# A change to a kernel

A Trainium2 kernel in Tile. Each change is traced through the code before it is run; then its result is given, and at the end why.

## The inputs

From the reference program:

~~~python
D_MODEL = 1024
BATCH = 1
SEQ = 1024
DEPTH = 1
GRID_W = 64
CTX_LEN = 256
LRU_WIDTH = 1280
LRU_BLOCKS = 16
LRU_BLOCK = LRU_WIDTH // LRU_BLOCKS
LRU_CONV = 4
LRU_C = 8.0
RWKV_HEAD = 64
RWKV_WIDTH = 1024
RWKV_HEADS = RWKV_WIDTH // RWKV_HEAD
LORA_W = 64
LORA_A = 64
LORA_G = 160
RWKV_IN = 3 * RWKV_WIDTH + 2 * LORA_W + 2 * LORA_A + LORA_G
N_IN = 2 * LRU_WIDTH + RWKV_IN + 2 * D_MODEL
D_FF = ((8 * D_MODEL // 3 + 255) // 256) * 256
RMS_EPS = 1e-6
GN_EPS = 64e-5
L2_EPS = 1e-12
kernel_name = 'hybrid_rglru_rwkv7_prefix_block'
~~~

The reference program's inputs, by name, type and shape:

~~~text
x: float32 [1, 1024, 1024]
c: float32 [1, 1024]
ctx: float32 [1, 256, 1024]
c_ctx: float32 [1024]
norm_mix_g: float32 [1, 1024]
norm_ffn_g: float32 [1, 1024]
w_mod: float32 [1, 1024, 6144]
b_mod: float32 [1, 6144]
w_in: float32 [1, 1024, 8096]
lru_conv_w: float32 [1, 2, 4, 1280]
lru_conv_b: float32 [1, 2, 1280]
lru_wa: float32 [1, 2, 16, 80, 80]
lru_ba: float32 [1, 2, 1280]
lru_wx: float32 [1, 2, 16, 80, 80]
lru_bx: float32 [1, 2, 1280]
lru_lambda: float32 [1, 2, 1280]
w_o_lru: float32 [1, 1280, 1024]
rwkv_mu: float32 [1, 2, 3488]
rwkv_w0: float32 [1, 2, 1024]
rwkv_w2: float32 [1, 2, 64, 1024]
rwkv_a0: float32 [1, 2, 1024]
rwkv_a2: float32 [1, 2, 64, 1024]
rwkv_g2: float32 [1, 160, 1024]
rwkv_k_k: float32 [1, 1024]
rwkv_k_a: float32 [1, 1024]
rwkv_r_k: float32 [1, 16, 64]
rwkv_ln_g: float32 [1, 1024]
rwkv_ln_b: float32 [1, 1024]
w_o_rwkv: float32 [1, 1024, 1024]
w_out: float32 [1, 1024, 1024]
w_ffn_in: float32 [1, 1024, 5632]
w_ffn_out: float32 [1, 2816, 1024]
norm_final_g: float32 [1024]
~~~

## The kernel

This version passes the check below. Parts that the changes do not touch are left out, as marked.

~~~python
import math
from contextlib import ExitStack
import concourse.bass as bass
import concourse.tile as tile
from concourse import mybir
from concourse._compat import with_exitstack
F32 = mybir.dt.float32
F32R = mybir.dt.float32r
AF = mybir.ActivationFunctionType
ALU = mybir.AluOpType
AX = mybir.AxisListType
PSUM = bass.MemoryType.PSUM
DRAM = bass.MemoryType.DRAM
P = 128
D = 1024
KD = D // P
SEQ = 1024
CTX = 256
T = SEQ + CTX
GRID_W = 64
ROWS = SEQ // GRID_W
LRU = 1280
LBLK = 16
LB = 80
NH = 16
NU = 2 * NH
NSTEP = T // 32
DFF = 2816
KF = DFF // P
LORA_G2 = 32
C0 = math.exp(-0.5)
NEGC0 = -C0
RMS_EPS = 1e-6
GN_EPS = 64e-5
L2_EPS = 1e-12
SEGS = ((0, 512), (512, 512), (1024, 256))
UX0, UY0, R0, K0, V0, WD0, AD0, GD0, GL0, GR0 = 0, 10, 20, 28, 36, 44, 45, 46, 47, 55
NOSYNC = mybir.DependencyInfo(mybir.DependencyClass.NoSync, mybir.DependencyReason.DATA)
class Ctx:
    act_last = None
    def act(self, *a, **b):
        ins = self.nc.scalar.activation(*a, **b).ins
        if self.act_last is not None:
            self.tc.add_manual_dep(ins, self.act_last, NOSYNC, reason="table order")
        self.act_last = ins.name
def bcast(ap, axis, n):
    a = ap.unsqueeze(axis)
    shape = list(a.shape)
    shape[axis] = n
    return a.to_broadcast(shape)
def split(nc, hi, lo, src, eng=None):
    if eng is None:
        nc.scalar.copy(hi, src)
    else:
        eng.tensor_copy(hi, src)
    nc.vector.tensor_tensor(lo, src, hi.bitcast(F32), ALU.subtract)
def load_split(k, src, n, tag):
    nc = k.nc
    raw = k.wpool.tile([P, n], F32, name="wraw_" + tag, tag="wraw", bufs=k.wbufs[0])
    nc.sync.dma_start(raw, src)
    hi = k.wpool.tile([P, n], F32R, name="whi_" + tag, tag="whi", bufs=k.wbufs[1])
    lo = k.wpool.tile([P, n], F32R, name="wlo_" + tag, tag="wlo", bufs=k.wbufs[1])
    split(nc, hi, lo, raw)
    return hi, lo
def mm3(nc, out, wh, wl, xh, xl, first, last):
    nc.tensor.matmul(out, wh, xh, start=first, stop=False)
    nc.tensor.matmul(out, wh, xl, start=False, stop=False)
    nc.tensor.matmul(out, wl, xh, start=False, stop=last)
def rstd_all(k, pool, psum, src, n, tag, bufs=2):
    nc = k.nc
    sq = pool.tile([P, KD, n], F32, name="sq_" + tag, tag="sq", bufs=bufs)
    nc.scalar.activation(sq, src, AF.Square)
    ss = psum.tile([P, 512], F32, name="ss_" + tag, tag="ss", bufs=2)
    for kk in range(KD):
        nc.tensor.matmul(ss[:, 0:n], k.ones, sq[:, kk], start=(kk == 0), stop=(kk == KD - 1))
    rt = pool.tile([P, n], F32, name="rt_" + tag, tag="rt", bufs=2)
    nc.scalar.activation(rt, ss[:, 0:n], AF.Sqrt, bias=k.eps_rms, scale=1.0 / D)
    rs = pool.tile([P, n], F32, name="rs_" + tag, tag="rstd", bufs=5)
    nc.vector.reciprocal(rs, rt)
    return rs
def modulated(k, pool, src, rs, n, gs, sh, hi, lo, tag):
    nc = k.nc
    for kk in range(KD):
        t = pool.tile([P, n], F32, name=f"mt_{tag}_{kk}", tag="mt", bufs=4)
        nc.vector.scalar_tensor_tensor(t, src[:, kk], gs[:, kk:kk + 1], rs, ALU.mult, ALU.mult)
        nc.scalar.activation(hi[:, kk], t, AF.Identity, bias=sh[:, kk:kk + 1])
        nc.vector.scalar_tensor_tensor(lo[:, kk], t, sh[:, kk:kk + 1], hi[:, kk].bitcast(F32), ALU.add, ALU.subtract)
def adaln_pe(k, pool, psum, t, cs):
    nc = k.nc
    wm = pool.tile([P, 2, D], F32, name=f"wm{t}", tag="wm", bufs=2)
    nc.sync.dma_start(wm, k.A["w_mod"][t:t + 2].rearrange("t p f -> p t f"))
    ps = psum.tile([P, 2, 2], F32, name=f"psmod{t}", tag="psmod", bufs=2)
    for i in range(2):
        for kk in range(KD):
            nc.tensor.matmul(ps[:, i], wm[:, i, kk * P:(kk + 1) * P], k.csil[:, kk], start=(kk == 0), stop=(kk == KD - 1))
    nc.vector.tensor_tensor(k.modv[:, t:t + 2], ps, bcast(k.bmod[:, t:t + 2], 2, 2), ALU.add)
def adaln_dve(k, pool, csb, t, cs, n=2):
    nc = k.nc
    wm = pool.tile([P, n, D], F32, name=f"wmt{t}", tag="wmt", bufs=2 if n > 1 else 1)
    nc.sync.dma_start(wm, k.A["w_modT"][t - 8:t - 8 + n].rearrange("t p f -> p t f"))
    for i in range(n):
        for c in cs:
            scr = wm[:, i]
            if c < len(cs) - 1:
                scr = pool.tile([P, D], F32, name=f"scr{t}_{i}_{c}", tag="scr", bufs=1)
            nc.vector.scalar_tensor_tensor(scr, wm[:, i], 1.0, csb[:, c], ALU.mult, ALU.mult, accum_out=k.modv[:, t + i, c:c + 1])
    for c in cs:
        nc.vector.tensor_tensor(k.modv[:, t:t + n, c], k.modv[:, t:t + n, c], k.bmod[:, t:t + n], ALU.add)
def silu_rows(k, pool, n):
    csb = pool.tile([P, n, D], F32, name="csb")
    k.nc.sync.dma_start(csb, bcast(k.A["c_rows"][0:n], 0, P))
    k.nc.scalar.activation(csb, csb, AF.Silu)
    return csb
def small(k, name, shape, pool=None):
    t = (pool or k.cpool).tile(shape, F32, name="c_" + name)
    k.nc.sync.dma_start(t, k.A[name])
    return t
def phase0(k):
    nc, A = k.nc, k.A
# ... lines 120 to 122 left out
    k.ident = small(k, "ident", [P, P])
    k.gffn = small(k, "norm_ffn_g", [P, KD])
    k.gfin = small(k, "norm_final_g", [P, KD])
    k.ones = k.cpool.tile([P, P], F32, name="ones")
    nc.gpsimd.memset(k.ones, 1.0)
    k.eps_rms = k.cpool.tile([P, 1], F32, name="eps_rms")
    nc.gpsimd.memset(k.eps_rms, RMS_EPS)
    k.csil = k.cpool.tile([P, KD, 2], F32, name="csil")
    nc.scalar.activation(k.csil, cc, AF.Silu)
    k.modv = k.cpool.tile([P, 48, 2], F32, name="modv")
def phase0_h(k):
    nc, A = k.nc, k.A
    with k.tc.tile_pool(name="p0", bufs=1) as pool, k.tc.tile_pool(name="ps0", bufs=1, space=PSUM) as ps:
        csb = silu_rows(k, pool, 2)
        xs, rs = [], []
        for s in range(5):
            xt = pool.tile([P, KD, 256], F32, name=f"xt{s}")
# ... lines 140 to 146 left out
        gs = k.cpool.tile([P, 2, KD], F32, name="gs_mix")
        sh = k.cpool.tile([P, 2, KD], F32, name="sh_mix")
# ... lines 149 to 154 left out
def inproj(k, m, ps, has_ctx, mt=P, src=None):
    nc = k.nc
    src = k.A["w_in"][m] if src is None else src
    outs = [(ps.tile([P, 512], F32, name=f"pin{m}_{c}", tag="in", bufs=k.inbufs)[0:mt, 0:w], c, w) for c, w in SEGS[0:3 if has_ctx else 2]]
    for f in range(2):
        n = KD // 2 * mt
        raw = k.wpool.tile([P, n], F32, name=f"wraw{m}_{f}", tag="wraw", bufs=2)
        nc.sync.dma_start(raw, src[:, f * n:(f + 1) * n])
        hi = k.wpool.tile([P, n], F32R, name=f"whi{m}_{f}", tag="whi", bufs=2)
        lo = k.wpool.tile([P, n], F32R, name=f"wlo{m}_{f}", tag="wlo", bufs=2)
# ... lines 165 to 171 left out
def phase_ux(k):
    nc = k.nc
    k.inbufs = 3
    with k.tc.tile_pool(name="pux", bufs=1) as pool, k.tc.tile_pool(name="psux", bufs=2, space=PSUM) as ps, \
            k.tc.tile_pool(name="pl1", bufs=1) as k.lpool1, k.tc.tile_pool(name="plru", bufs=4) as lp:
# ... lines 177 to 180 left out
        for m in range(10):
            outs = inproj(k, UX0 + m, ps, True)
            u = pool.tile([P, T], F32, name=f"ux{m}", tag="ux")
# ... lines 184 to 191 left out
        fill = plain(k, pool, ps)
# ... lines 193 to 202 left out
        for _ in bg:
            pass
NFILL = 12
def plain(k, pool, ps, start=0):
    jobs = [(UY0 + i, k.uy_d, i) for i in range(10)]
    jobs += [(GL0 + i, k.gl_d, i) for i in range(8)] + [(GR0 + i, k.gr_d, i) for i in range(8)]
    for m, dst, i in jobs[start:]:
        for o, c, w in inproj(k, m, ps, False):
            u = pool.tile([P, 512], F32, name=f"ev{m}_{c}", tag="ev", bufs=1)
            k.nc.scalar.copy(u, o)
            k.nc.sync.dma_start(dst[i * P:(i + 1) * P, c:c + w], u)
        yield
def prio_next(k, g, off):
    with k.tc.high_priority(offset=off):
        next(g, None)
def lru_consts(k):
# ... lines 219 to 225 left out
    w = [k.lpool1.tile(n, F32, name=f"lt{i}") for i in range(5)]
# ... lines 227 to 239 left out
    k.cpos = k.lpool1.tile(n, F32, name="cpos")
    nc.vector.scalar_tensor_tensor(k.cpos, p, 2.0, ab, ALU.mult, ALU.add)
    nc.vector.tensor_scalar(k.cpos, k.cpos, 8.0, None, ALU.mult)
    k.cneg = k.lpool1.tile(n, F32, name="cneg")
    nc.vector.tensor_scalar(k.cneg, k.cpos, -1.0, None, ALU.mult)
UPAD = 3 + CTX + 3 + SEQ + 3
UQ = CTX + 3 + SEQ
LGB = (3, 4, 4, 6)
def lru_blocks(k, pool, ps):
    nc = k.nc
    ups = [k.lpool1.tile([LB, UPAD], F32, name=f"upad{i}") for i in range(2)]
# ... lines 251 to 254 left out
    def load(n):
        up = ups[n % 2]
        rows = slice(n * LB, (n + 1) * LB)
        nc.sync.dma_start(up[:, 3:3 + CTX], k.ux_d[rows, SEQ:T])
        nc.sync.dma_start(up[:, 6 + CTX:6 + CTX + SEQ], k.ux_d[rows, 0:SEQ])
        gw = pool.tile([LB, 2, 2, LB], F32, name=f"gw{n}", tag="gw", bufs=2)
        nc.sync.dma_start(gw, k.A["lru_w"][n])
        return up, gw
    def conv(n):
        up, gw = load(n)
        out = []
        for d in range(2):
            xc = pool.tile([LB, UQ], F32, name=f"lxc{n}_{d}", tag="lxc", bufs=LGB[3])
            tap = lambda j: up[:, j:j + UQ] if d == 0 else up[:, 6 - j:6 - j + UQ]
            nc.scalar.activation(xc, tap(3), AF.Identity, bias=k.lcb[:, n, d:d + 1], scale=k.lcw[:, n, d, 3:4])
            for j in range(3):
                nc.vector.scalar_tensor_tensor(xc, tap(j), k.lcw[:, n, d, j:j + 1], xc, ALU.mult, ALU.add)
            out.append([xc, gw])
        return out
# ... lines 274 to 278 left out
    for n in range(LBLK + 1):
# ... lines 280 to 283 left out
        if n < LBLK:
            gw = cur[0][1]
            sc = lambda v, d: v[:, n, d:d + 1]
            st = lambda nm, d, b: pool.tile([LB, UQ], F32, name=f"{nm}{n}_{d}", tag=nm, bufs=b)
            cur = [[cur[d][0], st("lg0", d, LGB[0]), st("lg1", d, LGB[1]), st("la", d, LGB[2])] for d in range(2)]
            for d in range(2):
                for g in range(2):
                    t = cur[d][1 + g]
                    for o, w in ((0, 1024), (1024, UQ - 1024)):
                        pg = ps.tile([LB, 1024], F32, name=f"pg{n}_{d}_{g}_{o}", tag="pg", bufs=2)
# ... lines 294 to 329 left out
def shift(k, pool, outs, m, mt, tag, bufs=1):
    nc = k.nc
    n = T if len(outs) == 3 else SEQ
    z = pool.tile([mt, n], F32, name=f"z{m}", tag=tag, bufs=bufs)
# ... lines 334 to 343 left out
def mu_consts(k):
    nc = k.nc
    k.mu = small(k, "mu", [P, 27, 2], k.hpool)
    k.mu2 = small(k, "mu2", [LORA_G2, 2], k.hpool)
    for n, mu, sh in (("cmu", k.mu, [P, 27]), ("cmu2", k.mu2, [LORA_G2, 1])):
        c = k.hpool.tile(sh, F32, name=n)
        flat = mu if len(mu.shape) == 3 else bcast(mu, 1, 1)
        nc.vector.tensor_reduce(c, flat, AX.X, ALU.add)
        nc.vector.tensor_scalar(c, c, -1.0, 1.0, ALU.mult, ALU.add)
        setattr(k, n, c)
def a2_consts(k):
    nc = k.nc
    k.blk2 = small(k, "blk2", [P, 2], k.c2pool)
    k.rkblk = small(k, "rkblk", [P, KD, 2], k.c2pool)
    k.kk_k = small(k, "rwkv_k_k", [P, KD], k.c2pool)
    k.ka = small(k, "rwkv_k_a", [P, KD], k.c2pool)
    k.ka1 = k.c2pool.tile([P, KD], F32, name="ka1")
    nc.vector.tensor_scalar(k.ka1, k.ka, -1.0, 1.0, ALU.mult, ALU.add)
    k.w0 = small(k, "rwkv_w0", [P, 2, KD], k.c2pool)
    k.a0 = small(k, "rwkv_a0", [P, 2, KD], k.c2pool)
def kk_norm(k, pool, ps, zk, j):
    nc = k.nc
    ss = ps.tile([P, 10, 2], F32, name=f"kss{j}", tag="aux")
    for o, n in SEGS:
        sq = pool.tile([P, 512], F32, name=f"ksq{j}_{o}", tag="ksq", bufs=2)
# ... lines 369 to 371 left out
    rt = pool.tile([P, 10, 2], F32, name=f"krt{j}", tag="krt", bufs=1)
    nc.scalar.activation(rt, ss, AF.Sqrt)
    nc.vector.tensor_scalar(rt, rt, L2_EPS, None, ALU.max)
    rr = pool.tile([P, 10, 2], F32, name=f"krr{j}", tag="krr", bufs=1)
    nc.vector.reciprocal(rr, rt)
    kk = pool.tile([P, T], F32, name=f"kk{j}", tag="kk", bufs=2)
    for o, n in SEGS:
        rx = pool.tile([P, 4, 2, 64], F32, name=f"krx{j}_{o}", tag="ksq", bufs=2)
        nc.scalar.copy(rx[:, 0:n // P], bcast(rr[:, o // P:o // P + n // P], 3, 64))
        pb = ps.tile([P, 512], F32, name=f"kpb{j}_{o}", tag="aux")
# ... lines 382 to 385 left out
def v_rows(k, pool, ps, zv, j):
    nc = k.nc
    for o, n in SEGS:
        nt = n // P
        vt = pool.tile([P, 4, P], F32, name=f"vt{j}_{o}", tag="vt")
        pv = ps.tile([P, 4, P], F32, name=f"pv{j}_{o}", tag="aux", bufs=1)
        for t in range(nt):
            nc.tensor.transpose(pv[:, t], zv[:, o + t * P:o + (t + 1) * P], k.ident)
        nc.scalar.copy(vt[:, 0:nt], pv[:, 0:nt])
        nc.sync.dma_start(k.v_d.rearrange("(t p) c -> p t c", p=P)[:, o // P:o // P + nt, j * P:(j + 1) * P], vt[:, 0:nt])
def step_of(d, c):
    lat = SEQ // 32
    c = c + 8 if c < lat else c - lat
    return c if d == 0 else (7 - c if c < 8 else 47 - c)
def steps(ap, d, c, n, by=1):
    a = step_of(d, c)
    return ap[a::(by if d == 0 else -by)][0:n]
WSEGS = ((1024, 0), (256, 512), (768,))
def wkv_operands(k, pool, ps, zr, zk, kk, j):
# ... lines 405 to 407 left out
    k.bc = pool.tile([P, 32, 16, 2], F32, name=f"bc{j}", tag="bc", bufs=1)
    def gates(o):
        sl = slice(o, o + n)
        Gs, as_ = [], []
        for d in range(2):
            G = k.gpad[d][k.gturn % 2]
            lo_, hi_ = (0, 64) if d == 0 else (1, 65)
            rs = slice(d * 64, d * 64 + 64)
            pz = ps.tile([P, 2, n], F32, name=f"pz{j}_{o}_{d}", tag="pz", bufs=1)
# ... lines 417 to 419 left out
            a = pool.tile([P, n], F32, name=f"av{j}_{o}_{d}", tag="av", bufs=4)
# ... lines 421 to 430 left out
    def operands(o, Gs, as_):
        lat = o < SEQ
        s0 = o // 64
        sl = slice(o, o + n)
        tl = lambda nm, d, b=4: pool.tile([P, n], F32, name=f"{nm}{j}_{o}_{d}", tag=nm, bufs=b)
        kds, kms = [], []
        for d in range(2):
# ... lines 438 to 441 left out
            em = pool.tile([P, 4, 65], F32, name=f"em{j}_{o}_{d}", tag="em", bufs=4)
# ... lines 443 to 448 left out
            kb = pool.tile([P, 4, 2, 2, 32], F32, name=f"kb{j}_{o}_{d}", tag="kb", bufs=3)
            kr = pool.tile([P, 4, 2, 2, 32], F32, name=f"kr{j}_{o}_{d}", tag="kr", bufs=3)
# ... lines 451 to 465 left out
            km = pool.tile([P, 4, 2, P], F32, name=f"km{j}_{o}_{d}", tag="km", bufs=2)
            pt = ps.tile([P, 4, P], F32, name=f"pkt{j}_{o}_{d}", tag="aux")
# ... lines 468 to 471 left out
        fl = lambda t, h, e, c: t[64 * h:64 * h + 64, e, c].rearrange("p x s -> p (x s)")
        pm = ps.tile([P, 2, 2, 4, 64], F32, name=f"pm{j}_{o}", tag="pm", bufs=1)
# ... lines 474 to 487 left out
        if lat:
            nc.gpsimd.tensor_tensor(kds[0], kds[0], kds[1], ALU.add)
            nc.gpsimd.tensor_tensor(kds[0], kds[0], zr[:, sl], ALU.mult)
            pbn = ps.tile([P, 2, 2], F32, name=f"pbn{j}_{o}", tag="aux")
# ... lines 492 to 499 left out
def wkv_inverse(k, pool, bc, j, ctx):
    nc = k.nc
    nm = f"{j}_{int(ctx)}"
    X = pool.tile([P, 32, 32], F32, name="X" + nm, tag="X", bufs=1)
    nc.gpsimd.memset(X, 0.0)
    nc.gpsimd.memset(X.rearrange("p a b -> p (a b)")[:, ::33], 1.0)
    bpt = pool.tile([P, 32, 32], F32, name="bp" + nm, tag="bp", bufs=1)
# ... lines 507 to 509 left out
    for t in range(31):
        m = 31 - t
        tmp = pool.tile([P, 256], F32, name=f"it{nm}_{t}", tag="itmp", bufs=1)
# ... lines 513 to 517 left out
    xo = pool.tile([P, 32, 32], F32, name="xo" + nm, tag="bp", bufs=1)
# ... lines 519 to 523 left out
        src = xo[32 * g:32 * g + 32]
# ... lines 525 to 532 left out
def phase_a2(k):
    nc = k.nc
    k.inbufs = 3
    with k.tc.tile_pool(name="pa2c", bufs=1) as cp, k.tc.tile_pool(name="pa2", bufs=2) as pool, \
            k.tc.tile_pool(name="psa2", bufs=2, space=PSUM) as ps:
        k.c2pool = cp
        a2_consts(k)
        k.pdec = cp.tile([P, 2, 20, KD], F32, name="pdec")
        k.reset = cp.tile([P, 261], F32, name="reset")
# ... lines 542 to 544 left out
        for d in range(2):
            g = [cp.tile([P, 4, 65], F32, name=f"gpad{d}_{i}") for i in range(2)]
# ... lines 547 to 549 left out
        k.msk = cp.tile([P, 2, 64], F32, name="msk")
        nc.sync.dma_start(k.msk, k.A["wkv_mask"])
        for n in ("w2", "a2"):
            t = cp.tile([P, D], F32, name="l" + n)
            nc.sync.dma_start(t, k.A["rwkv_" + n])
            setattr(k, n, t)
        k.bcc = cp.tile([P, 32, 4, 4, 2], F32, name="bcc")
# ... lines 557 to 560 left out
        for m, mt, src, dst in ((GD0, P, None, k.gd_d[0:P]), (28 + R0 - 1, LORA_G2, k.A["w_gd2"], k.gd_d[P:P + LORA_G2])):
# ... lines 562 to 564 left out
        fl = lambda b: b.rearrange("p t a b -> p t (a b)")
        invs = []
        def turn(n):
            for _ in range(n):
                while invs and next(invs[0], 0) == 0:
                    invs.pop(0)
        def prepare(j):
            zk = shift(k, pool, inproj(k, K0 + j, ps, True), K0 + j - R0, P, "zk", 2)
            zr = shift(k, pool, inproj(k, R0 + j, ps, False), j, P, "zr", 2)
            return zr, zk, kk_norm(k, pool, ps, zk, j)
        fill = plain(k, pool, ps, NFILL)
        nf, nd = 26 - NFILL, 0
# ... lines 577 to 593 left out
def interleave(main, nmain, bg, nbg):
    done = 0
    for i, _ in enumerate(main):
        while done < nbg * (i + 1) // nmain:
            prio_next(k, bg, 400)
            done += 1
    for _ in bg:
        pass
NRING = 3
ORDER = ([8, 9] + list(range(8)), [9, 8] + list(range(7, -1, -1)))
def wkv_setup(k):
    nc, bp = k.nc, k.bp
    z = lambda n, sh: bp.tile(sh, F32, name=n)
    k.skx = [z(f"skx{i}", [P, NU, P]) for i in range(NRING)]
    for i, t in enumerate(k.skx):
        (nc.vector.tensor_copy if i % 2 else nc.scalar.copy)(t[0:64, :, 0:64], bcast(k.ident[0:64, 0:64], 1, NU))
    k.xbd = [z(f"xbd{i}", [P, 8, 4, 32]) for i in range(2)]
    for t in k.xbd:
        nc.gpsimd.memset(t, 0.0)
    k.pb = z("pb", [64, 2, 2, 20, KD])
    nc.sync.dma_start(k.pb.rearrange("p h d e j -> p h (d e j)"), k.pd_d.rearrange("(h p) f -> p h f", p=64))
    k.xc = {}
    k.tvu = None
def chunk(s, d):
    return ORDER[d][s // 4], (s % 4 if d == 0 else 3 - s % 4)
def pair(ap, i0, i1):
    return ap[i0:i1 + 1:i1 - i0] if i1 > i0 else ap[i0::i1 - i0][0:2]
def chunk_id(s, d):
    b, c = chunk(s, d)
    return 4 * b + c
def new_tvu(k, s):
    nc = k.nc
    ts = []
    src = pair(k.v_d.rearrange("(c s) f -> c s f", s=32), chunk_id(s, 0), chunk_id(s, 1))
    for a in range(2):
        t = k.bpool.tile([P, 2, 8, 64], F32, name=f"tvu{s}_{a}", tag=f"tvu{a}", bufs=2)
        nc.sync.dma_start(t[64:96].rearrange("p d h i -> p d (h i)"), src[:, :, a * 512:a * 512 + 512].rearrange("d s f -> s d f"))
        ts.append(t)
    return ts
def wkv_load(k, s):
    nc = k.nc
    sk = k.skx[s % NRING]
    if s % 4 == 0:
        xc = k.bpool.tile([P, 4, 2, 4, 32], F32, name=f"xc{s}", tag="xc", bufs=2)
        nc.sync.dma_start(xc.rearrange("p n a v t -> p (n a v t)"), k.x_d[:, s:s + 4].rearrange("p s f -> p (s f)"))
        k.xc[s // 4] = xc
    nc.sync.dma_start(sk[0:64, :, 64:P], k.kr_d[s])
    nc.sync.dma_start(sk[64:P].rearrange("p u f -> p (u f)"), k.kbm_d[s].rearrange("r u f -> r (u f)"))
def wkv_chain(k, s):
    nc, pool, ps = k.nc, k.bpool, k.psb
    lat = s >= 8
    if k.tvu is None:
        k.tvu = new_tvu(k, s)
        for t in k.tvu:
            nc.vector.memset(t[0:64], 0.0)
    tvu = k.tvu
    sk = k.skx[s % NRING]
    nxt = new_tvu(k, s + 1) if s + 1 < NSTEP else None
    xb = k.xbd[s % 2]
    for g in range(4):
        gr = slice(32 * g, 32 * g + 32)
        nc.gpsimd.tensor_copy(xb[gr, :, g], k.xc[s // 4][gr, s % 4].rearrange("p a v t -> p (a v) t"))
    unit = lambda a, d, i: d * NH + a * 8 + i
    ru, rs = [], []
    for a in range(2):
        t = ps.tile([P, 2, 4, 64], F32, name=f"ru{s}_{a}", tag="ru", bufs=2)
        for g in range(4):
            for v in range(4):
                i = (g % 2) * 4 + v
                nc.tensor.matmul(t[32 * g:32 * g + 32, 0, v], sk[0:96, unit(a, g // 2, i), 96:P], tvu[a][0:96, g // 2, i], start=True, stop=True)
        r = pool.tile([P, 4, 64], F32, name=f"rs{s}_{a}", tag="rs", bufs=2)
        nc.scalar.copy(r, t[:, 0])
        ru.append(t)
        rs.append(r)
    yield
    for a in range(2):
        for v in range(4):
            nc.tensor.matmul(ru[a][:, 1, v], xb[:, a * 4 + v].rearrange("p a b -> p (a b)"), rs[a][:, v], start=True, stop=True)
        for g in range(4):
            gr = slice(32 * g, 32 * g + 32)
            h0 = (g % 2) * 4
            (nc.scalar.copy if g % 2 else nc.vector.tensor_copy)(tvu[a][96:P, g // 2, h0:h0 + 4], ru[a][gr, 1])
    yield
    m = slice(0, 96 if lat else 64)
    ys = pool.tile([96, 2, D], F32, name=f"ys{s}", tag="ys", bufs=2) if lat else None
    for a in range(2):
        for d in range(2):
            b, c = chunk(s, d)
            py = ps.tile([P, 8, 64], F32, name=f"py{s}_{a}_{d}", tag="py", bufs=3)
            for i in range(8):
                nc.tensor.matmul(py[m, i], sk[:, unit(a, d, i), m], tvu[a][:, d, i], start=True, stop=True)
            if nxt is not None:
                nt = nxt[a][0:64, d]
                if s % 2 == 0:
                    nc.scalar.copy(nt, py[0:64])
                else:
                    b1, c1 = chunk(s + 1, d)
                    pv = k.pb[:, :, d, b1 * 2 + c1 // 2, a * 4:a * 4 + 4].rearrange("p h j -> p j h")
                    nc.vector.tensor_tensor(nt.rearrange("p (j h) i -> p j h i", h=2), py[0:64].rearrange("p (j h) i -> p j h i", h=2), bcast(pv, 3, 64), ALU.mult)
            if lat:
                nc.scalar.copy(ys[64:96, d, a * 512:a * 512 + 512], py[64:96].rearrange("p v i -> p (v i)"))
        yield
    if lat:
        yd = pair(k.y_d.rearrange("d (c s) f -> (d c) s f", s=32), chunk_id(s, 0), 32 + chunk_id(s, 1))
        nc.sync.dma_start(yd.rearrange("d s f -> s d f"), ys[64:96])
    k.tvu = nxt
def lru_out(k, pool, ps):
    nc, A = k.nc, k.A
    for q in range(2):
        sl = slice(q * 512, q * 512 + 512)
        hs = []
        for i in range(10):
            r = slice(i * P, (i + 1) * P)
            h = pool.tile([P, 512], F32, name=f"lh{q}_{i}", tag="lh", bufs=2)
            u = pool.tile([P, 512], F32, name=f"lu{q}_{i}", tag="lu", bufs=2)
            nc.sync.dma_start(h, k.lru_d[r, sl])
            nc.sync.dma_start(u, k.uy_d[r, sl])
            k.act(u, u, AF.Gelu_apprx_tanh)
            nc.vector.tensor_tensor(h, h, u, ALU.mult)
            hi = pool.tile([P, 512], F32R, name=f"lhi{q}_{i}", tag="lhi", bufs=10)
            lo = pool.tile([P, 512], F32R, name=f"llo{q}_{i}", tag="llo", bufs=10)
            split(nc, hi, lo, h)
            hs.append((hi, lo))
        yield
        for o in range(KD):
            raw = pool.tile([P, 10 * P], F32, name=f"olr{q}_{o}", tag="olr", bufs=1)
            nc.sync.dma_start(raw, A["w_o_lru"][o])
            whi = pool.tile([P, 10 * P], F32R, name=f"olh{q}_{o}", tag="olh", bufs=2)
            wlo = pool.tile([P, 10 * P], F32R, name=f"oll{q}_{o}", tag="oll", bufs=2)
            split(nc, whi, wlo, raw)
            g = pool.tile([P, 512], F32, name=f"olg{q}_{o}", tag="olg", bufs=2)
            nc.sync.dma_start(g, k.gl_d[o * P:(o + 1) * P, sl])
            nc.scalar.activation(g, g, AF.Sigmoid)
            p = ps.tile([P, 512], F32, name=f"pol{q}_{o}", tag="fl", bufs=3)
            for i in range(10):
                c = slice(i * P, (i + 1) * P)
                mm3(nc, p, whi[:, c], wlo[:, c], hs[i][0], hs[i][1], i == 0, i == 9)
            t = pool.tile([P, 512], F32, name=f"olt{q}_{o}", tag="olt", bufs=2)
            nc.vector.tensor_tensor(t, p, g, ALU.mult)
            nc.sync.dma_start(k.t1_d[o * P:(o + 1) * P, sl], t)
            yield
def phase_b(k):
    with k.tc.tile_pool(name="olp", bufs=1) as op, k.tc.tile_pool(name="pso", bufs=1, space=PSUM) as pso, \
            k.tc.tile_pool(name="bp", bufs=1) as k.bp, k.tc.tile_pool(name="bpool", bufs=1) as k.bpool, \
            k.tc.tile_pool(name="psb", bufs=1, space=PSUM) as k.psb:
        fill = lru_out(k, op, pso)
        for _ in range(10):
            next(fill)
        wkv_setup(k)
        for s in range(NRING):
            wkv_load(k, s)
        for s in range(NSTEP):
            if s % 5 == 3:
                next(fill, None)
            for _ in wkv_chain(k, s):
                pass
            if s + NRING < NSTEP:
                wkv_load(k, s + NRING)
        for _ in fill:
            pass
def group_norm(k, pool, ps, tb):
    nc = k.nc
    tok = slice(tb * P, (tb + 1) * P)
    big = lambda nm: pool.tile([P, NH, 64], F32, name=f"{nm}{tb}", tag=nm)
    sm = lambda nm: pool.tile([P, NH], F32, name=f"{nm}{tb}", tag=nm)
    flat = lambda t: t.rearrange("p a i -> p (a i)")
    y, y1, v = big("gy"), big("gy1"), big("gv")
    for t, src in ((y, k.y_d[0, tok]), (y1, k.y_d[1, tok]), (v, k.v_d[tok])):
        nc.sync.dma_start(flat(t), src)
    nc.vector.tensor_tensor(y, y, y1, ALU.add)
    s, s2, rt, rs = sm("gs"), sm("gs2"), sm("grt"), sm("grs")
    nc.vector.tensor_reduce(s, y, AX.X, ALU.add)
    nc.vector.tensor_scalar(s, s, 1.0 / 64, None, ALU.mult)
    nc.vector.tensor_tensor(y, y, bcast(s, 2, 64), ALU.subtract)
    nc.scalar.activation(y1, y, AF.Square)
    nc.vector.tensor_reduce(s2, y1, AX.X, ALU.add)
    nc.scalar.activation(rt, s2, AF.Sqrt, bias=k.eps_gn, scale=1.0 / 64)
    nc.vector.reciprocal(rs, rt)
    nc.vector.tensor_tensor(y, y, bcast(rs, 2, 64), ALU.mult)
    nc.vector.tensor_tensor(flat(y), flat(y), k.lng, ALU.mult)
    nc.vector.tensor_tensor(flat(y), flat(y), k.lnb, ALU.add)
    nc.vector.tensor_tensor(v, v, bcast(k.bonus[:, tb].rearrange("p j h -> p (j h)"), 2, 64), ALU.mult)
    nc.vector.tensor_tensor(y, y, v, ALU.add)
    pg = ps.tile([P, D], F32, name=f"pgate{tb}", tag="pgate", bufs=1)
    for q in range(2):
        c = slice(q * 512, q * 512 + 512)
        nc.tensor.matmul(pg[:, c], k.gd1[:, tok], k.g21[:, c], start=True, stop=False)
        nc.tensor.matmul(pg[:, c], k.gd2[:, tok], k.g22[:, c], start=False, stop=True)
    nc.vector.tensor_tensor(flat(y), flat(y), pg, ALU.mult)
    pt = ps.tile([P, KD, P], F32, name=f"prw{tb}", tag="prw", bufs=1)
    for j in range(KD):
        nc.tensor.transpose(pt[:, j], flat(y)[:, j * P:(j + 1) * P], k.ident)
    nc.scalar.copy(k.rwT[:, :, tok], pt)
def proj(k, ps, name, w, nk, xs):
    nc = k.nc
    p = ps.tile([P, 512], F32, name=name, tag="mm")
    for kk in range(nk):
        c = slice(kk * P, (kk + 1) * P)
        mm3(nc, p, w[0][:, c], w[1][:, c], xs[0](kk), xs[1](kk), kk == 0, kk == nk - 1)
    return p
def phase_c1(k):
    nc, A, tc = k.nc, k.A, k.tc
    with tc.tile_pool(name="pc1", bufs=1) as cp, tc.tile_pool(name="psc1", bufs=3, space=PSUM) as ps:
        t1 = cp.tile([P, KD, SEQ], F32, name="t1")
        k.rwT = k.x1
        with tc.tile_pool(name="pc1a", bufs=2) as gp:
            for n, src, sh in (("gd1", k.gd_d[0:P], [P, SEQ]), ("gd2", k.gd_d[P:P + LORA_G2], [LORA_G2, SEQ]),
                               ("g21", A["rwkv_g2"][0:P], [P, D]), ("g22", A["rwkv_g2"][P:P + LORA_G2], [LORA_G2, D]),
                               ("lng", A["rwkv_ln_g"], [P, D]), ("lnb", A["rwkv_ln_b"], [P, D])):
                t = gp.tile(sh, F32, name="n_" + n, bufs=1)
                nc.sync.dma_start(t, src)
                setattr(k, n, t)
            for tb in range(8):
                group_norm(k, gp, ps, tb)
            nc.sync.dma_start(t1, k.t1_d.rearrange("(o p) t -> p o t", p=P))
        with tc.tile_pool(name="pc1b", bufs=1) as bp, tc.tile_pool(name="pc1g", bufs=2) as lp:
            rhi = bp.tile([P, KD, SEQ], F32R, name="rhi")
            rlo = bp.tile([P, KD, SEQ], F32R, name="rlo")
            csb = silu_rows(k, bp, 1)
            for tb in range(8):
                s = slice(tb * P, tb * P + P)
                split(nc, rhi[:, :, s], rlo[:, :, s], k.rwT[:, :, s])
            nc.sync.dma_start(k.x1, A["xT"])
            for o in range(KD):
                w = load_split(k, A["w_o_rwkv"][o], D, f"or{o}")
                g = lp.tile([P, SEQ], F32, name=f"gr{o}", tag="g")
                nc.sync.dma_start(g, k.gr_d[o * P:(o + 1) * P])
                nc.scalar.activation(g, g, AF.Sigmoid)
                for q in range(2):
                    sl = slice(q * 512, q * 512 + 512)
                    p = proj(k, ps, f"por{q}_{o}", w, KD, (lambda i: rhi[:, i, sl], lambda i: rlo[:, i, sl]))
                    nc.vector.tensor_tensor(g[:, sl], p, g[:, sl], ALU.mult)
                nc.vector.tensor_tensor(t1[:, o], t1[:, o], g, ALU.add)
                for i in range(2):
                    adaln_dve(k, lp, csb, 16 + 4 * o + 2 * i, (0,))
        with tc.tile_pool(name="pc1m", bufs=1) as bp:
            mhi = bp.tile([P, KD, SEQ], F32R, name="mhi")
            mlo = bp.tile([P, KD, SEQ], F32R, name="mlo")
            for o in range(KD):
                split(nc, mhi[:, o], mlo[:, o], t1[:, o])
            for o in range(KD):
                w = load_split(k, A["w_out"][o], D, f"wo{o}")
                for q in range(2):
                    sl = slice(q * 512, q * 512 + 512)
                    p = proj(k, ps, f"pwo{q}_{o}", w, KD, (lambda i: mhi[:, i, sl], lambda i: mlo[:, i, sl]))
                    nc.vector.scalar_tensor_tensor(k.x1[:, o, sl], p, k.modv[:, 16 + o, 0:1], k.x1[:, o, sl], ALU.mult, ALU.add)
FGROUPS = ((0, 6), (6, 6), (12, 5), (17, 5))
def phase_c2(k):
    nc, A, tc = k.nc, k.A, k.tc
    with tc.tile_pool(name="pc2", bufs=1) as cp:
        hhi = cp.tile([P, KD, SEQ], F32R, name="fhi")
        hlo = cp.tile([P, KD, SEQ], F32R, name="flo")
        gs = cp.tile([P, KD], F32, name="gs_ffn")
        nc.vector.tensor_scalar(gs, k.modv[:, 32:40, 0], 1.0, None, ALU.add)
        nc.vector.tensor_tensor(gs, gs, k.gffn, ALU.mult)
        sh = cp.tile([P, KD], F32, name="sh_ffn")
        nc.vector.tensor_copy(sh, k.modv[:, 24:32, 0])
        with tc.tile_pool(name="pc2n", bufs=2) as pool, tc.tile_pool(name="psc2n", bufs=2, space=PSUM) as ps:
            for s in range(4):
                sl = slice(s * 256, s * 256 + 256)
                rs = rstd_all(k, pool, ps, k.x1[:, :, sl], 256, f"f{s}")
                modulated(k, pool, k.x1[:, :, sl], rs, 256, gs, sh, hhi[:, :, sl], hlo[:, :, sl], f"f{s}")
        with tc.tile_pool(name="pc2f", bufs=2) as pool, tc.tile_pool(name="psc2", bufs=2, space=PSUM) as ps:
            for f0, nf in FGROUPS:
                ahi = pool.tile([P, 6, SEQ], F32R, name=f"ahi{f0}", tag="ahi", bufs=1)
                alo = pool.tile([P, 6, SEQ], F32R, name=f"alo{f0}", tag="alo", bufs=1)
                for i in range(nf):
                    f = f0 + i
                    wg = load_split(k, A["w_ffn_in"][f], D, f"fg{f}")
                    wu = load_split(k, A["w_ffn_in"][KF + f], D, f"fu{f}")
                    for q in range(2):
                        sl = slice(q * 512, q * 512 + 512)
                        xs = (lambda j: hhi[:, j, sl], lambda j: hlo[:, j, sl])
                        pg = proj(k, ps, f"pfg{f}_{q}", wg, KD, xs)
                        pu = proj(k, ps, f"pfu{f}_{q}", wu, KD, xs)
                        a = pool.tile([P, 512], F32, name=f"sil{f}_{q}", tag="sil")
                        nc.scalar.activation(a, pg, AF.Silu)
                        nc.vector.tensor_tensor(a, a, pu, ALU.mult)
                        split(nc, ahi[:, i, sl], alo[:, i, sl], a)
                for o in range(KD):
                    w = load_split(k, A["w_ffn_out"][o][:, f0 * P:(f0 + nf) * P], nf * P, f"fo{f0}_{o}")
                    for q in range(2):
                        sl = slice(q * 512, q * 512 + 512)
                        p = proj(k, ps, f"pfo{f0}_{o}_{q}", w, nf, (lambda j: ahi[:, j, sl], lambda j: alo[:, j, sl]))
                        nc.vector.scalar_tensor_tensor(k.x1[:, o, sl], p, k.modv[:, 40 + o, 0:1], k.x1[:, o, sl], ALU.mult, ALU.add)
def phase_out(k):
    nc, tc = k.nc, k.tc
    with tc.tile_pool(name="pout", bufs=2) as pool, tc.tile_pool(name="psout", bufs=2, space=PSUM) as ps:
        for s in range(4):
            sl = slice(s * 256, s * 256 + 256)
            rs = rstd_all(k, pool, ps, k.x1[:, :, sl], 256, f"o{s}")
            xn = pool.tile([P, KD, 256], F32, name=f"xo{s}", tag="xn")
            for kk in range(KD):
                nc.vector.scalar_tensor_tensor(xn[:, kk], k.x1[:, kk, sl], k.gfin[:, kk:kk + 1], rs, ALU.mult, ALU.mult)
            nc.sync.dma_start(k.out.rearrange("(k p) t -> p k t", p=P)[:, :, sl], xn)
def scratch(k):
    d = k.dpool
    t = lambda n, s: d.tile(s, F32, name=n)
    k.ux_d = t("ux_d", [LRU, T])
    k.lru_d = t("lru_d", [LRU, SEQ])
    k.uy_d = t("uy_d", [LRU, SEQ])
    k.gl_d = t("gl_d", [D, SEQ])
    k.gr_d = t("gr_d", [D, SEQ])
    k.gd_d = t("gd_d", [P + LORA_G2, SEQ])
    k.v_d = t("v_d", [T, D])
    k.kr_d = t("kr_d", [NSTEP, 64, NU, 64])
    k.kbm_d = t("kbm_d", [NSTEP, 64, NU, P])
    k.x_d = t("x_d", [P, NSTEP, 256])
    k.pd_d = t("pd_d", [P, 2 * 20 * KD])
    k.t1_d = t("t1_d", [D, SEQ])
    k.y_d = t("y_d", [2, SEQ, D])
@with_exitstack
def tile_hybrid_block(ctx: ExitStack, tc: tile.TileContext, A, out, stop=None, dump=None):
    k = Ctx()
    k.tc, k.nc, k.A, k.out = tc, tc.nc, A, out
    pool = lambda *a, **b: ctx.enter_context(tc.tile_pool(*a, **b))
    k.cpool = pool(name="cpool", bufs=1)
    k.dpool = pool(name="dpool", bufs=1, space=DRAM)
    scratch(k)
    def end(name, **arrs):
        if dump is not None and stop == name:
            for n, a in ((n, arrs[n]) for n in dump):
                k.nc.sync.dma_start(dump[n], a)
        return stop == name
    phase0(k)
    with ExitStack() as ha:
        k.hpool = hp = ha.enter_context(tc.tile_pool(name="hpool", bufs=1))
        k.hhi = hp.tile([P, KD, T], F32R, name="hhi")
        k.hlo = hp.tile([P, KD, T], F32R, name="hlo")
        k.wpool = ha.enter_context(tc.tile_pool(name="wpool", bufs=2))
# ... lines 924 to 929 left out
        k.bonus = k.cpool.tile([P, 8, 8, 2], F32, name="bonus")
# ... lines 931 to 934 left out
    if end("b", y=k.y_d, lruh=k.lru_d, uy=k.uy_d, gl=k.gl_d, gr=k.gr_d):
        return
    k.wpool = pool(name="wpoolc", bufs=2)
    k.wbufs = (2, 2)
    xp = pool(name="xpool", bufs=1)
    k.x1 = xp.tile([P, KD, SEQ], F32, name="x1")
    k.eps_gn = k.cpool.tile([P, 1], F32, name="eps_gn")
    k.nc.vector.memset(k.eps_gn, GN_EPS)
    phase_c1(k)
    if end("c1", x1=k.x1):
        return
    phase_c2(k)
    phase_out(k)
def unlayout(r):
    import numpy as np
    return np.ascontiguousarray(np.asarray(r).T.reshape(GRID_W, ROWS, D).transpose(1, 0, 2).reshape(1, SEQ, D))
# ... lines 951 to 955 left out
    def ktiles(a):
        return ca(a.reshape(-1, P, a.shape[1]).transpose(1, 0, 2))
    def wtiles(w):
        kin, n = w.shape
        return ca(w.reshape(kin // P, P, n // P, P).transpose(2, 1, 0, 3).reshape(n // P, P, kin))
    def cols(v):
        return ca(v.reshape(-1, P).T)
    o = {}
    x = g["x"][0].reshape(ROWS, GRID_W, D).transpose(1, 0, 2).reshape(SEQ, D)
    o["xT"] = ktiles(x.T)
# ... lines 966 to 985 left out
    wg = w[:, z + 3456:6048]
# ... lines 987 to 1010 left out
    o["w_o_rwkv"] = wtiles(g["w_o_rwkv"])
# ... lines 1012 to 1015 left out
_INS = ['x', 'c', 'ctx', 'c_ctx', 'norm_mix_g', 'norm_ffn_g', 'w_mod', 'b_mod', 'w_in', 'lru_conv_w', 'lru_conv_b',
# ... lines 1017 to 1019 left out
def kernel(**inputs):
# ... lines 1021 to 1027 left out
    for name, a in layout({n: inputs[n] for n in _INS}).items():
        a = _np.ascontiguousarray(a)
        arrays[f"in_{name}_dram"] = a
        args[name] = nc.dram_tensor(f"in_{name}_dram", a.shape, _mybir.dt.from_np(a.dtype), kind="ExternalInput").ap()
    out = nc.dram_tensor("out_0_dram", (D, SEQ), F32, kind="ExternalOutput").ap()
# ... lines 1033 to 1037 left out
~~~

## The check

Each version is built for the chip and then run in the instruction-level simulator with its race detector on. The run must end, and the outputs must be finite and agree with the reference within bounds. A version can fail by a data race, a semaphore race, a deadlock, NaN or inf, wrong values, a read of memory that it has not written, or a refusal by the build. The simulator fills memory that was never written with NaN and refuses most reads of bytes that still belong to an earlier tile. Tile gives a tile its slot at its first write; tiles of one tag take their slots in the order in which the code first writes them, while other ready work may be reordered; a deadlock over slots is found when the kernel is built.

## Change 1, to the kernel above

~~~diff
--- before.py
+++ after.py
@@ -127,6 +127,9 @@
     nc.gpsimd.memset(k.ones, 1.0)
     k.eps_rms = k.cpool.tile([P, 1], F32, name="eps_rms")
     nc.gpsimd.memset(k.eps_rms, RMS_EPS)
+    k.eps_gn = k.cpool.tile([P, 1], F32, name="eps_gn")
+    nc.gpsimd.memset(k.eps_gn, GN_EPS)
+    k.gbufs = 1
     k.csil = k.cpool.tile([P, KD, 2], F32, name="csil")
     nc.scalar.activation(k.csil, cc, AF.Silu)
     k.modv = k.cpool.tile([P, 48, 2], F32, name="modv")
@@ -600,6 +603,7 @@
     for _ in bg:
         pass
 NRING = 3
+PB = 3000
 ORDER = ([8, 9] + list(range(8)), [9, 8] + list(range(7, -1, -1)))
 def wkv_setup(k):
     nc, bp = k.nc, k.bp
@@ -732,30 +736,75 @@
             nc.vector.tensor_tensor(t, p, g, ALU.mult)
             nc.sync.dma_start(k.t1_d[o * P:(o + 1) * P, sl], t)
             yield
+HALVES = ((2, 3, 4, 5), (0, 1, 6, 7))
+HSEGS = (((256, 0, 512),), ((0, 0, 256), (768, 256, 256)))
+def half_load(k, half, dst, src):
+    for t, c, w in HSEGS[half]:
+        k.nc.sync.dma_start(dst[..., c:c + w], src[..., t:t + w])
 def phase_b(k):
-    with k.tc.tile_pool(name="olp", bufs=1) as op, k.tc.tile_pool(name="pso", bufs=1, space=PSUM) as pso, \
-            k.tc.tile_pool(name="bp", bufs=1) as k.bp, k.tc.tile_pool(name="bpool", bufs=1) as k.bpool, \
-            k.tc.tile_pool(name="psb", bufs=1, space=PSUM) as k.psb:
-        fill = lru_out(k, op, pso)
-        for _ in range(10):
-            next(fill)
-        wkv_setup(k)
-        for s in range(NRING):
-            wkv_load(k, s)
-        for s in range(NSTEP):
-            if s % 5 == 3:
-                next(fill, None)
-            for _ in wkv_chain(k, s):
+    nc, tc = k.nc, k.tc
+    with tc.tile_pool(name="bp", bufs=1, side="right") as k.bp, tc.tile_pool(name="bpool", bufs=1, side="right") as k.bpool, \
+            tc.tile_pool(name="pso", bufs=1, space=PSUM) as pso, tc.tile_pool(name="psb", bufs=1, space=PSUM) as k.psb:
+        steps = iter(range(NSTEP))
+        def run(n):
+            for _ in range(n):
+                s = next(steps)
+                with tc.high_priority(offset=PB):
+                    for _ in wkv_chain(k, s):
+                        pass
+                    if s + NRING < NSTEP:
+                        wkv_load(k, s + NRING)
+        with tc.tile_pool(name="olp", bufs=1) as op:
+            fill = lru_out(k, op, pso)
+            for _ in range(10):
+                next(fill)
+            wkv_setup(k)
+            for s in range(NRING):
+                wkv_load(k, s)
+            csb = silu_rows(k, op, 1)
+            for i in range(26):
+                if i % 2 == 1:
+                    next(fill, None)
+                adaln_dve(k, op, csb, 16 + i, (0,), 1)
+                if i == 25:
+                    for t in range(42, 48):
+                        adaln_dve(k, op, csb, t, (0,), 1)
+                run(1)
+            for _ in fill:
                 pass
-            if s + NRING < NSTEP:
-                wkv_load(k, s + NRING)
-        for _ in fill:
-            pass
-def group_norm(k, pool, ps, tb):
+        run(2)
+        with tc.tile_pool(name="gnb", bufs=1) as gp, tc.tile_pool(name="gnr", bufs=1) as rp:
+            gn_consts(k, gp, 0)
+            rhl = [rp.tile([P, KD, 512], F32R, name=f"r{x}0") for x in ("hi", "lo")]
+            k.wpool, k.wbufs = gp, (1, 2)
+            for i, tb in enumerate((3, 4, 2, 5)):
+                if tb == 2:
+                    run(4)
+                group_norm(k, gp, pso, tb, 0, rhl)
+            run(4)
+            def keep(o, g):
+                nc.sync.dma_start(k.t1_d[o * P:(o + 1) * P, 256:768], g)
+            for o in range(KD):
+                rwkv_out(k, gp, pso, 0, o, rhl, keep)
+                if o % 2 == 1:
+                    run(1)
+def gn_consts(k, pool, half):
+    A = k.A
+    for n, src, sh in (("gd1", k.gd_d[0:P], [P, 512]), ("gd2", k.gd_d[P:P + LORA_G2], [LORA_G2, 512])):
+        t = pool.tile(sh, F32, name=f"n_{n}{half}", tag=n, bufs=1)
+        half_load(k, half, t, src)
+        setattr(k, n, t)
+    for n, src, sh in (("g21", A["rwkv_g2"][0:P], [P, D]), ("g22", A["rwkv_g2"][P:P + LORA_G2], [LORA_G2, D]),
+                       ("lng", A["rwkv_ln_g"], [P, D]), ("lnb", A["rwkv_ln_b"], [P, D])):
+        t = pool.tile(sh, F32, name=f"n_{n}{half}", tag=n, bufs=1)
+        k.nc.sync.dma_start(t, src)
+        setattr(k, n, t)
+def group_norm(k, pool, ps, tb, half, rhl):
     nc = k.nc
     tok = slice(tb * P, (tb + 1) * P)
-    big = lambda nm: pool.tile([P, NH, 64], F32, name=f"{nm}{tb}", tag=nm)
-    sm = lambda nm: pool.tile([P, NH], F32, name=f"{nm}{tb}", tag=nm)
+    col = slice(HALVES[half].index(tb) * P, (HALVES[half].index(tb) + 1) * P)
+    big = lambda nm: pool.tile([P, NH, 64], F32, name=f"{nm}{tb}", tag=nm, bufs=k.gbufs)
+    sm = lambda nm: pool.tile([P, NH], F32, name=f"{nm}{tb}", tag=nm, bufs=2)
     flat = lambda t: t.rearrange("p a i -> p (a i)")
     y, y1, v = big("gy"), big("gy1"), big("gv")
     for t, src in ((y, k.y_d[0, tok]), (y1, k.y_d[1, tok]), (v, k.v_d[tok])):
@@ -771,72 +820,64 @@
     nc.vector.reciprocal(rs, rt)
     nc.vector.tensor_tensor(y, y, bcast(rs, 2, 64), ALU.mult)
     nc.vector.tensor_tensor(flat(y), flat(y), k.lng, ALU.mult)
-    nc.vector.tensor_tensor(flat(y), flat(y), k.lnb, ALU.add)
-    nc.vector.tensor_tensor(v, v, bcast(k.bonus[:, tb].rearrange("p j h -> p (j h)"), 2, 64), ALU.mult)
+    nc.gpsimd.tensor_tensor(v, v, bcast(k.bonus[:, tb].rearrange("p j h -> p (j h)"), 2, 64), ALU.mult)
+    nc.gpsimd.tensor_tensor(flat(v), flat(v), k.lnb, ALU.add)
     nc.vector.tensor_tensor(y, y, v, ALU.add)
-    pg = ps.tile([P, D], F32, name=f"pgate{tb}", tag="pgate", bufs=1)
     for q in range(2):
         c = slice(q * 512, q * 512 + 512)
-        nc.tensor.matmul(pg[:, c], k.gd1[:, tok], k.g21[:, c], start=True, stop=False)
-        nc.tensor.matmul(pg[:, c], k.gd2[:, tok], k.g22[:, c], start=False, stop=True)
-    nc.vector.tensor_tensor(flat(y), flat(y), pg, ALU.mult)
-    pt = ps.tile([P, KD, P], F32, name=f"prw{tb}", tag="prw", bufs=1)
-    for j in range(KD):
-        nc.tensor.transpose(pt[:, j], flat(y)[:, j * P:(j + 1) * P], k.ident)
-    nc.scalar.copy(k.rwT[:, :, tok], pt)
-def proj(k, ps, name, w, nk, xs):
-    nc = k.nc
-    p = ps.tile([P, 512], F32, name=name, tag="mm")
+        pg = ps.tile([P, 512], F32, name=f"pgate{tb}_{q}", tag="fl", bufs=3)
+        nc.tensor.matmul(pg, k.gd1[:, col], k.g21[:, c], start=True, stop=False)
+        nc.tensor.matmul(pg, k.gd2[:, col], k.g22[:, c], start=False, stop=True)
+        nc.vector.tensor_tensor(flat(y)[:, c], flat(y)[:, c], pg, ALU.mult)
+    for q in range(2):
+        pt = ps.tile([P, 4, P], F32, name=f"prw{tb}_{q}", tag="fl", bufs=3)
+        for j in range(4):
+            nc.tensor.transpose(pt[:, j], flat(y)[:, (4 * q + j) * P:(4 * q + j + 1) * P], k.ident)
+        split(nc, rhl[0][:, 4 * q:4 * q + 4, col], rhl[1][:, 4 * q:4 * q + 4, col], pt)
+def rwkv_out(k, pool, ps, half, o, rhl, sink):
+    nc = k.nc
+    w = load_split(k, k.A["w_o_rwkv"][o], D, f"or{half}_{o}")
+    rows = slice(o * P, (o + 1) * P)
+    g = pool.tile([P, 512], F32, name=f"gr{half}_{o}", tag="gg", bufs=2)
+    t = pool.tile([P, 512], F32, name=f"gt{half}_{o}", tag="gt", bufs=2)
+    half_load(k, half, g, k.gr_d[rows])
+    half_load(k, half, t, k.t1_d[rows])
+    nc.scalar.activation(g, g, AF.Sigmoid)
+    p = proj(k, ps, f"por{half}_{o}", w, KD, (lambda i: rhl[0][:, i], lambda i: rhl[1][:, i]))
+    nc.vector.tensor_tensor(g, p, g, ALU.mult)
+    nc.gpsimd.tensor_tensor(g, g, t, ALU.add)
+    sink(o, g)
+def proj(k, ps, name, w, nk, xs, tag="fl", bufs=3):
+    nc = k.nc
+    p = ps.tile([P, 512], F32, name=name, tag=tag, bufs=bufs)
     for kk in range(nk):
         c = slice(kk * P, (kk + 1) * P)
         mm3(nc, p, w[0][:, c], w[1][:, c], xs[0](kk), xs[1](kk), kk == 0, kk == nk - 1)
     return p
+def mix_out(k, ps, half, mhl):
+    for o in range(KD):
+        w = load_split(k, k.A["w_out"][o], D, f"wo{half}_{o}")
+        p = proj(k, ps, f"pwo{half}_{o}", w, KD, (lambda i: mhl[0][:, i], lambda i: mhl[1][:, i]))
+        x = k.x1[:, o, half * 512:half * 512 + 512]
+        k.nc.vector.scalar_tensor_tensor(x, p, k.modv[:, 16 + o, 0:1], x, ALU.mult, ALU.add)
 def phase_c1(k):
     nc, A, tc = k.nc, k.A, k.tc
-    with tc.tile_pool(name="pc1", bufs=1) as cp, tc.tile_pool(name="psc1", bufs=3, space=PSUM) as ps:
-        t1 = cp.tile([P, KD, SEQ], F32, name="t1")
-        k.rwT = k.x1
-        with tc.tile_pool(name="pc1a", bufs=2) as gp:
-            for n, src, sh in (("gd1", k.gd_d[0:P], [P, SEQ]), ("gd2", k.gd_d[P:P + LORA_G2], [LORA_G2, SEQ]),
-                               ("g21", A["rwkv_g2"][0:P], [P, D]), ("g22", A["rwkv_g2"][P:P + LORA_G2], [LORA_G2, D]),
-                               ("lng", A["rwkv_ln_g"], [P, D]), ("lnb", A["rwkv_ln_b"], [P, D])):
-                t = gp.tile(sh, F32, name="n_" + n, bufs=1)
-                nc.sync.dma_start(t, src)
-                setattr(k, n, t)
-            for tb in range(8):
-                group_norm(k, gp, ps, tb)
-            nc.sync.dma_start(t1, k.t1_d.rearrange("(o p) t -> p o t", p=P))
-        with tc.tile_pool(name="pc1b", bufs=1) as bp, tc.tile_pool(name="pc1g", bufs=2) as lp:
-            rhi = bp.tile([P, KD, SEQ], F32R, name="rhi")
-            rlo = bp.tile([P, KD, SEQ], F32R, name="rlo")
-            csb = silu_rows(k, bp, 1)
-            for tb in range(8):
-                s = slice(tb * P, tb * P + P)
-                split(nc, rhi[:, :, s], rlo[:, :, s], k.rwT[:, :, s])
-            nc.sync.dma_start(k.x1, A["xT"])
-            for o in range(KD):
-                w = load_split(k, A["w_o_rwkv"][o], D, f"or{o}")
-                g = lp.tile([P, SEQ], F32, name=f"gr{o}", tag="g")
-                nc.sync.dma_start(g, k.gr_d[o * P:(o + 1) * P])
-                nc.scalar.activation(g, g, AF.Sigmoid)
-                for q in range(2):
-                    sl = slice(q * 512, q * 512 + 512)
-                    p = proj(k, ps, f"por{q}_{o}", w, KD, (lambda i: rhi[:, i, sl], lambda i: rlo[:, i, sl]))
-                    nc.vector.tensor_tensor(g[:, sl], p, g[:, sl], ALU.mult)
-                nc.vector.tensor_tensor(t1[:, o], t1[:, o], g, ALU.add)
-                for i in range(2):
-                    adaln_dve(k, lp, csb, 16 + 4 * o + 2 * i, (0,))
-        with tc.tile_pool(name="pc1m", bufs=1) as bp:
-            mhi = bp.tile([P, KD, SEQ], F32R, name="mhi")
-            mlo = bp.tile([P, KD, SEQ], F32R, name="mlo")
-            for o in range(KD):
-                split(nc, mhi[:, o], mlo[:, o], t1[:, o])
-            for o in range(KD):
-                w = load_split(k, A["w_out"][o], D, f"wo{o}")
-                for q in range(2):
-                    sl = slice(q * 512, q * 512 + 512)
-                    p = proj(k, ps, f"pwo{q}_{o}", w, KD, (lambda i: mhi[:, i, sl], lambda i: mlo[:, i, sl]))
-                    nc.vector.scalar_tensor_tensor(k.x1[:, o, sl], p, k.modv[:, 16 + o, 0:1], k.x1[:, o, sl], ALU.mult, ALU.add)
+    with tc.tile_pool(name="pc1", bufs=1) as cp, tc.tile_pool(name="psc1", bufs=1, space=PSUM) as ps:
+        for half in range(2):
+            half_load(k, half, k.x1[:, :, half * 512:half * 512 + 512], A["xT"])
+        hl = lambda nm: [cp.tile([P, KD, 512], F32R, name=nm + x) for x in ("hi", "lo")]
+        mid, rhl, out = hl("m0"), hl("r1"), hl("m1")
+        for o in range(KD):
+            t = cp.tile([P, 512], F32, name=f"mt{o}", tag="gt", bufs=2)
+            half_load(k, 0, t, k.t1_d[o * P:(o + 1) * P])
+            split(nc, mid[0][:, o], mid[1][:, o], t)
+        gn_consts(k, cp, 1)
+        for tb in (1, 6, 0, 7):
+            group_norm(k, cp, ps, tb, 1, rhl)
+        mix_out(k, ps, 0, mid)
+        for o in range(KD):
+            rwkv_out(k, cp, ps, 1, o, rhl, lambda o, g: split(nc, out[0][:, o], out[1][:, o], g))
+        mix_out(k, ps, 1, out)
 FGROUPS = ((0, 6), (6, 6), (12, 5), (17, 5))
 def phase_c2(k):
     nc, A, tc = k.nc, k.A, k.tc
@@ -864,8 +905,8 @@
                     for q in range(2):
                         sl = slice(q * 512, q * 512 + 512)
                         xs = (lambda j: hhi[:, j, sl], lambda j: hlo[:, j, sl])
-                        pg = proj(k, ps, f"pfg{f}_{q}", wg, KD, xs)
-                        pu = proj(k, ps, f"pfu{f}_{q}", wu, KD, xs)
+                        pg = proj(k, ps, f"pfg{f}_{q}", wg, KD, xs, "fl", 6)
+                        pu = proj(k, ps, f"pfu{f}_{q}", wu, KD, xs, "fl", 6)
                         a = pool.tile([P, 512], F32, name=f"sil{f}_{q}", tag="sil")
                         nc.scalar.activation(a, pg, AF.Silu)
                         nc.vector.tensor_tensor(a, a, pu, ALU.mult)
@@ -874,7 +915,7 @@
                     w = load_split(k, A["w_ffn_out"][o][:, f0 * P:(f0 + nf) * P], nf * P, f"fo{f0}_{o}")
                     for q in range(2):
                         sl = slice(q * 512, q * 512 + 512)
-                        p = proj(k, ps, f"pfo{f0}_{o}_{q}", w, nf, (lambda j: ahi[:, j, sl], lambda j: alo[:, j, sl]))
+                        p = proj(k, ps, f"pfo{f0}_{o}_{q}", w, nf, (lambda j: ahi[:, j, sl], lambda j: alo[:, j, sl]), "fl", 6)
                         nc.vector.scalar_tensor_tensor(k.x1[:, o, sl], p, k.modv[:, 40 + o, 0:1], k.x1[:, o, sl], ALU.mult, ALU.add)
 def phase_out(k):
     nc, tc = k.nc, k.tc
@@ -885,7 +926,8 @@
             xn = pool.tile([P, KD, 256], F32, name=f"xo{s}", tag="xn")
             for kk in range(KD):
                 nc.vector.scalar_tensor_tensor(xn[:, kk], k.x1[:, kk, sl], k.gfin[:, kk:kk + 1], rs, ALU.mult, ALU.mult)
-            nc.sync.dma_start(k.out.rearrange("(k p) t -> p k t", p=P)[:, :, sl], xn)
+            t0 = (256, 512, 0, 768)[s]
+            nc.sync.dma_start(k.out.rearrange("(k p) t -> p k t", p=P)[:, :, t0:t0 + 256], xn)
 def scratch(k):
     d = k.dpool
     t = lambda n, s: d.tile(s, F32, name=n)
@@ -938,8 +980,6 @@
     k.wbufs = (2, 2)
     xp = pool(name="xpool", bufs=1)
     k.x1 = xp.tile([P, KD, SEQ], F32, name="x1")
-    k.eps_gn = k.cpool.tile([P, 1], F32, name="eps_gn")
-    k.nc.vector.memset(k.eps_gn, GN_EPS)
     phase_c1(k)
     if end("c1", x1=k.x1):
         return
~~~

### Trace

1. The diff, hunk by hunk.
 - `phase0`: `k.eps_gn` now comes from a GpSimd memset in `cpool`; `k.gbufs = 1`.
 - `PB = 3000`; `HALVES`, `HSEGS` and `half_load` cut tokens into a middle and an outer half.
 - `phase_b`: `bp`/`bpool` on `side="right"`, 40 chain steps through `run`, and adaLN 16..47 moved into `olp`. Group norm of blocks 3, 4, 2, 5 and their output projection go into `gnb`/`gnr`.
 - `group_norm`: per-half columns, bonus and `lnb` on GpSimd, PSUM tag `fl`, split straight from PSUM.
 - `rwkv_out`, `mix_out` and `proj` (tag `fl`) are new or changed; `phase_c1` is rewritten.
 - `phase_c2`: `fl` with 6 buffers. `phase_out`: permuted store. The late `eps_gn` is removed.

2. Does `iter(range(NSTEP))` run dry or leave steps over? NSTEP = 1280/32 = 40. Calls: 26 in the `olp` loop, 2 after it, 4 at `tb == 2`, 4 after the norms, and 1 at each of o = 1, 3, 5, 7. The sum is 40, so the last call takes s = 39 and no StopIteration arises. The local name `steps` hides the module function only inside `phase_b`, which does not call that function.

3. Are the `y_d` rows written before each norm reads them? After 28 steps s//4 has covered 0..6. `ORDER[0]` gives 8,9,0,1,2,3,4 and `ORDER[1]` gives 9,8,7,6,5,4,3. Blocks finished in both directions are 3 and 4, the first two read. After 32 steps forward adds 5 and backward adds 2, which are the next two. Blocks 0, 1, 6 and 7 are read in `phase_c1`, after step 39. The reads follow the writes in program order, and Tile makes dependencies and completion waits on `y_d`, a DRAM tile.

4. `lru_out` yields 1+8 per q, 18 in all. Ten are taken first, leaving 8 while i = 1, 3, ..., 25 offers 13; the rest return None. The final `for _ in fill` finds nothing left. Every `t1_d` write is therefore traced before `rwkv_out` reads it.

5. adaLN coverage: t = 16+i gives 16..41, and i = 25 adds 42..47. The old loop covered 16..47 in pairs, so the set is equal. With n = 1 the tile is `[P, 1, D]`, `csb[:, 0]` is `[P, D]`, and c = 0 = len(cs)-1 keeps `scr = wm[:, i]`, in place as before. `k.bmod` is made on left-out lines; the old `phase_c1` used it later than this, so it is still live.

6. Token mapping. Half 0 is `(256, 0, 512)`: tokens 256..767 go to columns 0..511. tb = 3 has index 1, columns 128..255, tokens 384..511, which is block 3. Half 1: columns 0..255 are tokens 0..255, and columns 256..511 are tokens 768..1023. tb = 6 has index 2, columns 256..383, tokens 768..895, correct. `y`, `v` and `bonus` use the true `tb`; `gd1`/`gd2` use `col`. In x1, s = 0,1,2,3 starts at tokens 256, 512, 0, 768, exactly the tuple in `phase_out`. `phase_c2` mixes no tokens, so its order is immaterial.

7. Does `keep` destroy something? It stores the finished half 0 into `t1_d[..., 256:768]`, whose old bytes were loaded into `t` first and then added. The add depends on that load, and the store depends on the add. `phase_c1` reads those columns into `mid`, while half 1 reads only columns 0..255 and 768..1023 of `t1_d`, still the LRU term. Each term enters once.

8. Arithmetic of the norm: old (y·lng + lnb) + v·bonus, new y·lng + (v·bonus + lnb), then the gate. Only rounding differs. Both GpSimd operations touch `v`, `bonus` and `lnb`, all SBUF. The add in `rwkv_out` has `g` and `t` in SBUF, while the product with `p` stays on VectorE. No GpSimd operand lies in PSUM.

9. PSUM. `pso` has `fl` × 3 and `psb` has `ru` × 2 and `py` × 3: 8 banks. `pg` and `pt` are 512 fp32, one bank each. In `psc1` only `fl` × 3; in `psc2` `fl` × 6. Could ScalarE and VectorE read `pt` together in `split`, the collision the Trainium skill's PSUM page warns of? The subtraction takes `hi.bitcast(F32)`, written by the ScalarE copy, so it waits for that read. It has one PSUM input, which is allowed.

10. SBUF in KiB. `bp`: 48+8+2.5 = 58.5. `bpool`: 16+8+2+16 = 42. `olp`: 8+40+5+20+4+4 = 81, plus `csb` 4 and `wmt` 4, making 89. The sum is 189.5. `gnb`: constants 20, norm tiles 12.5, `gg`/`gt` 8, weights 4+16, making 60.5; with `gnr` 32 the sum is 193. `phase_c1`: x1 32, weights 24, three pairs 96, constants 20, norm tiles 12.5, `gg`/`gt` 8, making 192.5. The visible part of `cpool` is a few KiB, against about 208 usable.

11. Can priority 3000 make a slot cycle? The chain's tiles live in `bpool`, `bp` and `psb`, which the low-priority work never uses. Within `fl` each tb takes pgate_0, pgate_1, prw_0, prw_1. With three slots, pgate_0 of block 2 may sit waiting for steps 28..31, but those need no `fl` slot. prw_0 fits in the third slot, and prw_1 takes a freed pgate slot. With `gbufs` 1, `gy`, `gy1` and `gv` go round in code order. `wraw` × 1 frees after its split. If a `y_d` store waits on an earlier norm read, that read precedes it in the program. No cycle forms.

12. First writes: `rhl[0]` and `rhl[1]` receive four column blocks for all 8 j before `rwkv_out`; `mid` is filled before `mix_out` 0 and `out` before `mix_out` 1. x1 is filled by `half_load`: one DMA for half 0, two for half 1. `eps_gn` is set in `phase0`. `load_split` uses `gp` with (1, 2), then `wpoolc` after `phase_b`. F32R operands are all written by `split`.

13. Open to the builder: `side="right"` and the index `[..., c:c + w]` appear nowhere in the printed old code, and the Trainium skill does not say. The pools still nest last-in, first-out, and the indexing is NumPy-like. Neither gives a concrete failure.

14. Weighing: no fault was followed to an end. The riskiest new access is the norm's read of `k.y_d[0, tok]` and `k.y_d[1, tok]` while the chain still runs. It is closed by `if tb == 2: run(4)` together with `run(2)` after 26 steps, and by tracked DRAM dependencies. The forecast is a pass, with a small remainder for a builder refusal or a scheduling surprise.

Verdict before the run: it passes the check (chance of passing: 82 in 100).

### Result

The version passed the check.

## Why change 1 passed

A near version produced NaN or inf:

~~~text
NonfiniteError: y_d_72 has 65536 nan elements, 50%
~~~

From that version to this one:

~~~diff
--- before.py
+++ after.py
@@ -787,8 +787,6 @@
             for o in range(KD):
                 rwkv_out(k, gp, pso, 0, o, rhl, keep)
-                if o % 4 == 3:
+                if o % 2 == 1:
                     run(1)
-            for _ in steps:
-                pass
 def gn_consts(k, pool, half):
     A = k.A
~~~

The easiest place to break was the count of chain steps. `run` takes one item from `steps` per trip and traces `wkv_chain` for it, so the calls must add up to `NSTEP` = 40. They do: 26 + 2 + 4 + 4, plus 4 from `if o % 2 == 1:` at o = 1, 3, 5, 7.

The near version had `if o % 4 == 3:`, true only at o = 3 and 7, so it ran 38 steps. Its `for _ in steps:` / `pass` then emptied the iterator without calling `run`, and s = 38 and 39 were never traced. For those steps `chunk` gives chunks 2 and 3 of block 7 forward, and chunks 1 and 0 of block 0 backward. So 64 rows of `y_d` stayed unwritten in each direction.

`group_norm` reads 128 rows of 1024, or 131072 elements. 64 × 1024 = 65536 is half, the message's "50%". The message names no read; likely it is `k.y_d[1, tok]` for tb = 0, which comes before tb = 7 in `(1, 6, 0, 7)`.

The deciding rule, that unwritten memory is filled with NaN, comes from the check. On a chip the norm would take in whatever bytes those rows held (not run).

The trace in hindsight. The forecast was right. Step 2 decided it: it summed the `run` calls to 40 and ended at s = 39, exactly the count the near version missed. Step 3 placed the reads of blocks 0, 1, 6 and 7 after that last step. Step 11 says that low-priority work never uses `bp` and `bpool`; that is false, since `wkv_setup` and the first three `wkv_load` calls are traced outside `tc.high_priority` and write tiles of both pools, though its conclusion of no cycle stands. Step 12 says that F32R operands are all written by `split`; `modulated` writes `fhi` and `flo` in `phase_c2`, which this change leaves as they were. Step 14 named the `y_d` reads made while the chain still runs, closed by `run(4)` and `run(2)`; the near run broke at the tail instead, which `if o % 2 == 1:` keeps right. The pass settles step 13's doubts, that the builder takes `side="right"` and `[..., c:c + w]`, and the slot-cycle question of step 11. Step 5 leaned on left-out lines for `k.bmod`, and step 10 saw only part of `cpool`.

To carry over. When a fixed loop is replaced by an iterator drawn on from several places, add up the trips of every call against the total, and check that a final drain executes the remaining items instead of discarding them.
